# A change to a kernel

A Trainium2 kernel in Tile. Each change is traced through the code before it is run; then its result is given, and at the end why.

## The inputs

From the reference program:

~~~python
D_MODEL = 1024
BATCH = 1
SEQ = 256
DEPTH = 2
GRID_W = 64
CTX_LEN = 256
EPS = 1e-6
N_MOD = 6
ATTN_HEADS = 8
ATTN_KV_HEADS = 2
HEAD_DIM = 64
AXIS_DIM = HEAD_DIM // 2
ROPE_THETA = 10000.0
Q_BLOCK = 128
SSM_HEADS = 8
SSM_HEAD_DIM = 64
SSM_D_INNER = SSM_HEADS * SSM_HEAD_DIM
SSM_GROUPS = 2
SSM_STATE = 64
SSM_CONV_W = 3
SSM_CHUNK = 128
SSM_CONV_DIM = SSM_D_INNER + 2 * SSM_GROUPS * SSM_STATE
Q_DIM = ATTN_HEADS * HEAD_DIM
KV_DIM = ATTN_KV_HEADS * HEAD_DIM
IDX_K = Q_DIM
IDX_V = IDX_K + KV_DIM
IDX_Z = IDX_V + KV_DIM
IDX_XBC = IDX_Z + SSM_D_INNER
IDX_DT = IDX_XBC + SSM_CONV_DIM
IN_PROJ_DIM = IDX_DT + 2 * SSM_HEADS
MIX_OUT_DIM = Q_DIM + SSM_D_INNER
SC_CONV_W = 3
FFN_HIDDEN = -(-(8 * D_MODEL) // (3 * 256)) * 256
N_EVEN = (DEPTH + 1) // 2
N_ODD = DEPTH // 2
DEPTH_2 = 1
HG_HEADS = 4
HG_HEAD_DIM = 128
HG_WIDTH = HG_HEADS * HG_HEAD_DIM
DN_HEADS = 4
DN_HEAD_DIM = 128
DN_WIDTH = DN_HEADS * DN_HEAD_DIM
MIX_WIDTH = HG_WIDTH + DN_WIDTH
HG_CHUNK = 32
def setup_inputs(seed=0):
    out = dict(first_inputs(seed))
    for name, value in second_inputs(seed + 1).items():
        if name != "x":
            out[name + "_2"] = value
    return out
def setup_inputs(seed=0):
    import zlib
    import numpy as np
    out = dict(_drawn_inputs(seed))
    spreads = {}
    factors = {'ctx': 2.712,
     'hy_q_norm': 8.0,
     'hy_k_norm': 8.0,
     'hy_conv_b': 5.29,
     'hy_d_skip': 5.712,
     'hy_ssm_norm': 3.952,
     'ctx_2': 4.111,
     'c_ctx_2': 6.227,
     'norm1_w_2': 8.0,
     'norm2_w_2': 5.552,
     'hg_norm_w_2': 8.0,
     'dn_norm_w_2': 8.0,
     'b_group_2': 8.0,
     'b_expert_2': 53.019,
     'final_norm_w_2': 7.98}
    for name, (base, spread) in spreads.items():
        noise = np.random.default_rng([zlib.crc32(name.encode()), seed]).standard_normal(out[name].shape)
        drawn = base * np.exp(spread * noise) if base else spread * noise
        out[name] = jnp.asarray(drawn.astype(out[name].dtype))
    for name, factor in factors.items():
        out[name] = (out[name] * factor).astype(out[name].dtype)
    return out
~~~

## The kernel

This version passes the check below. Parts that the changes do not touch are left out, as marked.

~~~python
from contextlib import ExitStack
import numpy as np
import concourse.bass as bass
import concourse.tile as tile
from concourse import mybir
from concourse._compat import with_exitstack
F32 = mybir.dt.float32
F32R = mybir.dt.float32r
U32 = mybir.dt.uint32
I32 = mybir.dt.int32
AF = mybir.ActivationFunctionType
ALU = mybir.AluOpType
AX = mybir.AxisListType
PSUM = bass.MemoryType.PSUM
DRAM = bass.MemoryType.DRAM
P = 128
D = 1024
KT = D // P
EPS = 1e-6
_COLS = [
    ("c1", 8), ("c1c", 8), ("c2", 8), ("c2c", 8),
    ("nm0", 8), ("nm1", 8), ("nf0", 8), ("nf1", 8), ("n12", 8), ("n22", 8),
# ... lines 23 to 25 left out
_ROWS = [
# ... lines 27 to 29 left out
_CST = [
# ... lines 31 to 33 left out
def _offsets(spec):
    o, out = 0, {}
    for n, w in spec:
        out[n] = (o, w)
        o += w
    return out, o
_COFF, _CW = _offsets(_COLS)
_ROFF, _RW = _offsets(_ROWS)
_SOFF, _SW = _offsets(_CST)
_BIG = ["x", "ctx", "ctx_2", "ada_w", "ffn_w_gate", "ffn_w_up", "ffn_w_down", "hy_w_in", "hy_w_out",
        "sc_w_in", "sc_w_out", "w_mod_2", "w_in_2", "w_out_2", "w_gate_2", "w_up_2", "w_down_2"]
_SHAPES = {
# ... lines 46 to 55 left out
    def put(name, v):
        o, w = _SOFF[name]
        c[:, o:o + w] = np.asarray(v, np.float32).reshape(P, w)
# ... lines 59 to 88 left out
    def vec(v):
        return v.reshape(-1, P).T
    def mat(w):
        return w.reshape(KT, P, -1).transpose(1, 0, 2).reshape(P, -1)
# ... lines 93 to 119 left out
def tile_model(ctx: ExitStack, tc: tile.TileContext, aps: dict, out: bass.AP, dbg=None):
    nc = tc.nc
    stop = (dbg or {}).get("stop")
    cp = ctx.enter_context(tc.tile_pool(name="cp", bufs=1))
    ring = ctx.enter_context(tc.tile_pool(name="ring", bufs=1))
    sp = ctx.enter_context(tc.tile_pool(name="sp", bufs=2))
    dram = ctx.enter_context(tc.tile_pool(name="dram", bufs=1, space=DRAM))
    NRAW, NHL = 3, 3
    cols_sb = cp.tile([P, _CW], F32, name="cols_sb")
    rows_sb = cp.tile([P, _RW], F32, name="rows_sb")
    cst = cp.tile([P, _SW], F32, name="cst")
# ... lines 131 to 133 left out
    def col(n):
        o, w = _COFF[n]
        return cols_sb[:, o:o + w]
    def row(n):
        o, w = _ROFF[n]
        return rows_sb[:, o:o + w]
    def cs(n):
        o, w = _SOFF[n]
        return cst[:, o:o + w]
    ident, ones = cs("ident"), cs("ones")
# ... lines 144 to 146 left out
    def banks(**tags):
        pst.close()
        psum["pool"] = pst.enter_context(tc.tile_pool(name="ps" + "".join(tags), bufs=1, space=PSUM))
        psum["tags"] = tags
    banks(A=5, F=2, G=1)
    def bank(name="b", tag=None):
        t = tag or tagsel[0]
        return psum["pool"].tile([P, 512], F32, tag=t, name=name, bufs=psum["tags"][t])
    side = []
    rate = [1]
    def pool(name):
        return tc.tile_pool(name=name, bufs=1, side="right" if tagsel[0] == "F" else "left")
# ... lines 159 to 173 left out
    def drain():
        while side:
            pump()
    def mm(o, l, r, start=True, stop=True):
        nc.tensor.matmul(o, l, r, start=start, stop=stop)
    def mm3(o, l, r, start, stop):
        mm(o, l[0], r[0], start, False)
        mm(o, l[0], r[1], False, False)
        mm(o, l[1], r[0], False, stop)
    def f32(a):
        return a.bitcast(F32)
    cidx = [0]
    def evict(o, i):
        cidx[0] += 1
        if cidx[0] % 2:
            nc.scalar.copy(o, i)
        else:
            nc.vector.tensor_copy(o, i)
    def split_to(hi, lo, src):
        nc.scalar.copy(hi, src)
        nc.vector.tensor_sub(lo, src, f32(hi))
    def raw_tile(src, a, n):
        raw = ring.tile([P, 2048], F32, tag="raw", name="raw", bufs=NRAW)
        v = raw[:, :a * n].rearrange("p (a n) -> p a n", a=a)
        nc.sync.dma_start(v, src)
        return v
    def wsplit(raw, a, n):
        r = 1024 // n
        out = []
        for k0 in range(0, a, r):
            m = min(r, a - k0)
            hi = ring.tile([P, 1024], F32R, tag="whi", name="whi", bufs=NHL)
            lo = ring.tile([P, 1024], F32R, tag="wlo", name="wlo", bufs=NHL)
            hi = hi[:, :m * n].rearrange("p (a n) -> p a n", a=m)
            lo = lo[:, :m * n].rearrange("p (a n) -> p a n", a=m)
            split_to(hi, lo, raw[:, k0:k0 + m, :])
            out += [(hi[:, k, :], lo[:, k, :]) for k in range(m)]
        return out
    def wtile(src, a, n):
        r = wsplit(raw_tile(src, a, n), a, n)
        pump(rate[0])
        return r
    def wsrc(w, k0, nk, c0, n):
        return w[k0 * P:(k0 + nk) * P, c0:c0 + n].rearrange("(a p) n -> p a n", p=P)
    negh = cp.tile([P, 64], F32, name="negh")
    nc.gpsimd.memset(negh, -0.5)
    def rsq(o, i, scale, eps, shape=None):
        nc.gpsimd.tensor_scalar(o, i, scale, eps, op0=ALU.mult, op1=ALU.add)
        n = 1
        for s in o.shape[1:]:
            n *= s
        e = negh[:o.shape[0], :n]
        if len(o.shape) == 3:
            e = e.rearrange("p (a b) -> p a b", a=o.shape[1])
        nc.gpsimd.tensor_tensor(o, o, e, op=ALU.pow)
    csil = {}
    for s, (a, b) in (("1", ("c1", "c1c")), ("2", ("c2", "c2c"))):
        t = cp.tile([P, KT, 32], F32, name="csil" + s)
        nc.gpsimd.memset(t, 0.0)
        nc.scalar.activation(t[:, :, 0], col(a), AF.Silu)
        nc.scalar.activation(t[:, :, 1], col(b), AF.Silu)
        csil[s] = t
    MATS = [(aps["ada_w"][0], "1"), (aps["ada_w"][1], "1"), (aps["w_mod_2"], "2")]
    def run(g):
        try:
            while True:
                next(g)
        except StopIteration as e:
            return e.value
    def gemv(m, s):
        w, cn = MATS[m]
        o = bank("gv", "G")
        bs = sp.tile([4, 512], F32, tag="gvb", name="gvb", bufs=1)
        nc.gpsimd.dma_start(bs, aps["bias"][m, s])
        for kt in range(KT):
            raw = ring.tile([P, 2048], F32, tag="raw", name="raw", bufs=NRAW)
            nc.sync.dma_start(raw, w[kt * P:(kt + 1) * P, s * 2048:(s + 1) * 2048])
            for g in range(4):
                mm(o[32 * g:32 * g + 32, :], csil[cn][:, kt, :], raw[:, g * 512:(g + 1) * 512], kt == 0, False)
            yield
        for g in range(4):
            mm(o[32 * g:32 * g + 32, :], cs("sel")[:4, g * 32:(g + 1) * 32], bs, False, True)
        r = sp.tile([P, 512], F32, tag="gvr", name="gvr", bufs=1)
        nc.scalar.copy(r, o)
        return r
    def gv_cols(r, nr, name):
        t = bank()
        for j in range(4):
            nc.tensor.transpose(t[:, j * P:(j + 1) * P], r[:, j * P:(j + 1) * P], ident)
        v = t.rearrange("p (j g r) -> p r g j", j=4, g=4)
        outs = []
        for i in range(nr):
            c = cp.tile([P, 4, 4], F32, name=f"{name}_{i}")
            nc.vector.tensor_copy(c, v[:, i])
            outs.append(c.rearrange("p g j -> p (g j)"))
        return outs
    def gv_row(r, half, name):
        d = dram.tile([2, 512], F32, name=name + "_d")
        nc.gpsimd.dma_start(d, r[64 * half:64 * half + 33:32, :])
        return d
    def bc_row(d, gp):
        b = gp.tile([P, D], F32, name="gbc")
        nc.gpsimd.dma_start(b, d.rearrange("a b -> (a b)").unsqueeze(0).to_broadcast([P, D]))
        return b
    MOD = {}
    def need(k):
        while k not in MOD:
            pump()
        return MOD[k]
    def mods(m, parts):
        for i in parts:
            r = yield from gemv(m, i)
            if i == 0:
                MOD[f"c1_{m}"] = gv_cols(r, 1 if m == 1 else 2, f"ma{m}")
            elif i == 1:
                MOD[f"g1_{m}"] = gv_row(r, 0, f"g1_{m}")
                MOD[f"sh2_{m}"] = gv_cols(r, 1, f"mb{m}")[0][:, 8:16]
            else:
                MOD[f"sc2_{m}"] = gv_cols(r, 1, f"mc{m}")[0][:, 0:8]
                MOD[f"g2_{m}"] = gv_row(r, 1, f"g2_{m}")
    def acol(sc, nw, name):
        a = cp.tile([P, 8], F32, name=name)
        nc.vector.scalar_tensor_tensor(a, sc, 1.0, nw, op0=ALU.add, op1=ALU.mult)
        return a
    def rstd_of(x, np_):
        jk = np_.tile([P, D], F32, tag="junk", name="junk", bufs=1)
        ss = sp.tile([P, 1], F32, tag="ss", name="ss", bufs=4)
        nc.scalar.activation(jk, x, AF.Square, accum_out=ss)
        rs = sp.tile([P, 1], F32, tag="rs", name="rs", bufs=4)
        rsq(rs, ss, 1.0 / D, EPS)
        return rs
    def norm_mod(*args, **kw):
        run(norm_steps(*args, **kw))
    def norm_steps(xs, a, sh, hi, lo, off, src=None, xsplit=None):
        with pool("nrm") as np_:
            xn = []
            for b in range(2):
                n = np_.tile([P, D], F32, tag="xn", name="xn", bufs=2)
# ... lines 312 to 321 left out
            for k in range(KT):
# ... lines 323 to 325 left out
                h = np_.tile([P, 256], F32, tag="hf", name="hf", bufs=3)
# ... lines 327 to 331 left out
    X = [cp.tile([P, D], F32, name=f"x{b}") for b in range(2)]
    for b in range(2):
        nc.gpsimd.dma_start(X[b], aps["x"][b * P:(b + 1) * P, :])
    def residual(b, n, o, g, tp):
        t = tp.tile([P, 512], F32, tag="rt", name="rt", bufs=2)
        nc.vector.tensor_mul(t, o, g[:, n * 512:(n + 1) * 512])
        nc.vector.tensor_add(X[b][:, n * 512:(n + 1) * 512], X[b][:, n * 512:(n + 1) * 512], t)
    def out_proj(w, lh, ll, gd, first=None):
        with tc.tile_pool(name="op", bufs=1) as op:
# ... lines 341 to 351 left out
    def dump(name, ap):
        if dbg is not None and name in dbg:
            nc.gpsimd.dma_start(dbg[name], ap)
    def hybrid(begin):
        w = aps["hy_w_in"]
        with ExitStack() as stack:
            hp = stack.enter_context(tc.tile_pool(name="hy", bufs=1))
            proj = ExitStack()
            hh = proj.enter_context(tc.tile_pool(name="hyh", bufs=1))
            hi = hh.tile([P, KT, 512], F32R, name="h_hi")
            lo = hh.tile([P, KT, 512], F32R, name="h_lo")
            with tc.tile_pool(name="nrm0", bufs=1) as np_:
                xT = np_.tile([P, KT, 512], F32, name="xT")
                for s in range(2):
                    xn = []
                    for b in range(2):
                        n = np_.tile([P, D], F32, tag="xn", name="xn", bufs=4)
# ... lines 369 to 390 left out
            hs = proj.enter_context(tc.tile_pool(name="hys", bufs=1))
            sds = stack.enter_context(ExitStack())
            sd = sds.enter_context(tc.tile_pool(name="ssd", bufs=1, side="right"))
            xbc = [sd.tile([P, 512], F32, name=f"xbc{f}") for f in range(6)]
            def conv(f, o):
                cw = col("hcw").rearrange("p (f j) -> p f j", f=6)
                t = hs.tile([P, 512], F32, tag="rp", name="cv", bufs=3)
                nc.scalar.activation(t, o, AF.Identity, bias=col("hcb")[:, f:f + 1], scale=cw[:, f, 1:2])
                t2 = t.rearrange("p (s t) -> p s t", s=2)
                o2 = o.rearrange("p (s t) -> p s t", s=2)
                nc.vector.scalar_tensor_tensor(t2[:, :, 1:], o2[:, :, :255], cw[:, f, 0:1], t2[:, :, 1:],
                                               op0=ALU.mult, op1=ALU.add)
                nc.vector.scalar_tensor_tensor(t2[:, :, :255], o2[:, :, 1:], cw[:, f, 2:3], t2[:, :, :255],
                                               op0=ALU.mult, op1=ALU.add)
                nc.scalar.activation(xbc[f], t, AF.Silu)
            dwh = hs.tile([P, KT * 16], F32R, name="dwh")
            dwl = hs.tile([P, KT * 16], F32R, name="dwl")
# ... lines 408 to 412 left out
            dtT = sd.tile([16, 512], F32, name="dtT")
# ... lines 414 to 426 left out
            rope_c = hp.tile([P, 2, 2, 64], F32, name="rope_c")
            rope_s = hp.tile([P, 2, 2, 64], F32, name="rope_s")
# ... lines 429 to 435 left out
            gy = hp.tile([P, 4, 256], F32, name="gy")
            side.append(ssd(sd, xbc, dtT, gy))
            def rope(x, nh, i, b, dst):
                c = rope_c[:, i, b, :].unsqueeze(1).to_broadcast([P, nh, 64])
                s = rope_s[:, i, b, :].unsqueeze(1).to_broadcast([P, nh, 64])
                t = hs.tile([P, 512], F32, tag="rp", name="rp", bufs=3)
                t = t[:, :nh * 64].rearrange("p (h d) -> p h d", h=nh)
                nc.vector.tensor_mul(dst, x, c)
                nc.vector.tensor_mul(t[:, :, 0::2], x[:, :, 1::2], s[:, :, 0::2])
                nc.vector.tensor_mul(t[:, :, 1::2], x[:, :, 0::2], s[:, :, 1::2])
                nc.vector.tensor_add(dst, dst, t)
            v_sb = hp.tile([P, 4, P], F32, name="v_sb")
            kd = [hp.tile([P, 512], F32, name=f"kd{j}") for j in range(2)]
# ... lines 449 to 456 left out
            for b in range(4):
# ... lines 458 to 460 left out
                sq = hs.tile([P, 512], F32, tag="rp", name="sq", bufs=3)[:, :P].rearrange("p (h d) -> p h d", h=2)
                nc.scalar.activation(sq, kp, AF.Square)
                ss = hs.tile([P, 2], F32, tag="kss", name="kss", bufs=2)
                nc.vector.tensor_reduce(ss, sq, axis=AX.X, op=ALU.add)
                rk = hs.tile([P, 2], F32, tag="krs", name="krs", bufs=2)
                rsq(rk, ss, 1.0 / 64, EPS)
                kn = hs.tile([P, 2, 64], F32, tag="kn", name="kn", bufs=2)
                nc.vector.tensor_mul(kn, kp, rk.unsqueeze(2).to_broadcast([P, 2, 64]))
                k2 = hs.tile([P, 2, 2, 64], F32, tag="k2", name="k2", bufs=2)
# ... lines 470 to 480 left out
            qT = hp.tile([P, 4, 256], F32, name="qT")
            rq = hp.tile([P, 2, 8], F32, name="rq")
# ... lines 483 to 490 left out
            for b in range(2):
                qp = o[b].rearrange("p (h d) -> p h d", h=8)
                sq = hs.tile([P, 8, 64], F32, tag="rp", name="sq", bufs=3)
                nc.scalar.activation(sq, qp, AF.Square)
                ss = hs.tile([P, 8], F32, tag="qss", name="qss", bufs=2)
# ... lines 496 to 498 left out
                qr = hs.tile([P, 8, 64], F32, tag="qr", name="qr", bufs=2)
# ... lines 500 to 506 left out
            zs = hp.tile([P, 4, 256], F32, name="zs")
# ... lines 508 to 520 left out
            h2 = stack.enter_context(tc.tile_pool(name="h2", bufs=1))
            mt_hi = h2.tile([P, KT, 256], F32R, name="mt_hi")
            mt_lo = h2.tile([P, KT, 256], F32R, name="mt_lo")
            at = stack.enter_context(tc.tile_pool(name="at", bufs=1))
            def step(n):
                pump(n)
                if not side and not started:
                    sds.close()
                    started.append(True)
                    begin()
            started = []
            for b in range(2):
                po = bank("pv")
                for kv in range(2):
                    pt = at.tile([P, 4, 4, P], F32, tag="pt", name="pt", bufs=2)
                    for g in range(4):
# ... lines 537 to 540 left out
                        nb = at.tile([P, 1], F32, tag="nb", name="nb", bufs=4)
                        nc.vector.tensor_reduce(nb, s, axis=AX.X, op=ALU.max)
                        nc.vector.tensor_scalar(nb, nb, rq[:, b, h:h + 1], -1.0, op0=ALU.mult, op1=ALU.mult)
                        e = at.tile([P, 512], F32, tag="e", name="e", bufs=2)
                        l = at.tile([P, 1], F32, tag="l", name="l", bufs=4)
# ... lines 546 to 569 left out
            ss = hp.tile([P, 4], F32, name="gss")
# ... lines 571 to 582 left out
            def first(n):
                raw = ring.tile([P, 2048], F32, tag="raw", name="raw", bufs=NRAW)
                rv = raw.rearrange("p (a n) -> p a n", a=4)
                for kv in range(2):
                    nc.sync.dma_start(rv[64 * kv:64 * kv + 64],
                                      wo[kv * 256:(kv + 1) * 256, n * 512:(n + 1) * 512]
                                      .rearrange("(g d) n -> d g n", d=64))
                return wsplit(rv, 4, 512)
            out_proj(wo, mt_hi, mt_lo, need("g1_0"), first)
    def ssd(hp, xbc, dtT, gy):
# ... lines 593 to 595 left out
        x = hp.tile([P, 4, 16], F32, name="dtx")
        nc.vector.tensor_add(x, t[:, :64].rearrange("p (b c) -> p b c", b=4),
                             row("dtb").unsqueeze(1).to_broadcast([P, 4, 16]))
        dt = hp.tile([P, 4, 16], F32, name="dt")
        softplus(dt, x, hp, "dt")
        na = hp.tile([P, 16], F32, name="na")
        nc.scalar.activation(na, row("alog"), AF.Exp)
        da = hp.tile([P, 4, 16], F32, name="da")
# ... lines 604 to 618 left out
        cum = hp.tile([P, 4, 16], F32, name="cum")
        nc.vector.tensor_copy(cum, cv[:, 0])
        dec = hp.tile([P, 4, 16], F32, name="dec")
# ... lines 622 to 624 left out
        xt = hp.tile([P, 4, 512], F32, name="xt")
        bt = hp.tile([P, 4, P], F32, name="bt")
# ... lines 627 to 631 left out
        cb = hp.tile([P, 2, 2, P], F32, name="cb")
# ... lines 633 to 644 left out
        def states(dr, blks):
            o = bank("st")
            for i, b in enumerate(blks):
                xw = hp.tile([P, 8, 64], F32, tag="xw", name="xw", bufs=2)
                nc.vector.tensor_mul(xw, xt[:, b, :].rearrange("p (h d) -> p h d", h=8),
                                     dec[:, b, dr * 8:(dr + 1) * 8].unsqueeze(2).to_broadcast([P, 8, 64]))
                for g in range(2):
                    mm(o[64 * g:64 * g + 64, :256], bt[:, b, g * 64:(g + 1) * 64],
                       xw[:, 4 * g:4 * g + 4, :].rearrange("p h d -> p (h d)"), i == 0, i == len(blks) - 1)
            return o[:, :256].rearrange("p (h d) -> p h d", h=4)
        S = {}
        for dr in range(2):
            s0 = hp.tile([P, 4, 64], F32, name=f"s0_{dr}")
# ... lines 658 to 660 left out
        for dr in range(2):
            s1 = hp.tile([P, 4, 64], F32, name=f"s1_{dr}")
# ... lines 663 to 666 left out
        E = {}
        for j in range(4):
            G = {}
            for dr in range(2):
                e = hp.tile([P, 256], F32, tag=f"e{dr}", name="e", bufs=2)
                E[dr] = e
                for i in range(2):
# ... lines 674 to 678 left out
                    g = hp.tile([P, 2, P], F32, tag=f"g{dr}{i}", name="g", bufs=1)
# ... lines 680 to 691 left out
            for i in range(2):
# ... lines 693 to 696 left out
                for b in range(2):
                    m = hp.tile([P, P], F32, tag="mf", name="mf", bufs=2)
                    m2 = hp.tile([P, P], F32, tag="mb", name="mb", bufs=2)
# ... lines 700 to 713 left out
    def softplus(o, x, pool, name):
        t = pool.tile(list(x.shape), F32, name=name + "_sp")
        nc.scalar.activation(t, x, AF.Abs)
        nc.scalar.activation(t, t, AF.Exp, scale=-1.0)
        nc.scalar.activation(t, t, AF.Ln, bias=1.0)
        nc.vector.scalar_tensor_tensor(o, x, 0.0, t, op0=ALU.max, op1=ALU.add)
    def ffn(i, a, sh):
        wg, wu, wd = aps["ffn_w_gate"][i], aps["ffn_w_up"][i], aps["ffn_w_down"][i]
        with tc.tile_pool(name=f"ff{i}", bufs=1) as fp:
            hi = fp.tile([P, KT, 256], F32R, name="f_hi")
            lo = fp.tile([P, KT, 256], F32R, name="f_lo")
            norm_mod(X, a, sh, hi, lo, 0)
            with tc.tile_pool(name=f"fg{i}", bufs=1) as gp:
                ac = [gp.tile([P, D], F32, name=f"ac{b}") for b in range(2)]
# ... lines 728 to 748 left out
                for ci, (c0, n) in enumerate(chunks):
                    sl = []
                    for w in (wg, wu):
# ... lines 752 to 760 left out
                        for b in range(2):
                            if w is wg:
                                t = gp.tile([P, 512], F32, tag=f"sl{b}", name="sl", bufs=1)
# ... lines 764 to 769 left out
                    th = gp.tile([P, 4, 256], F32R, tag="th", name="th", bufs=2)
                    tl = gp.tile([P, 4, 256], F32R, tag="tl", name="tl", bufs=2)
# ... lines 772 to 779 left out
    def shortconv(a, sh, g1):
        w = aps["sc_w_in"]
        cw = col("scw").rearrange("p (f j) -> p f j", f=8)
        with tc.tile_pool(name="sc", bufs=1) as sc:
            hi = sc.tile([P, KT, 256], F32R, name="s_hi")
            lo = sc.tile([P, KT, 256], F32R, name="s_lo")
            mh = sc.tile([P, KT, 256], F32R, name="s_mh")
            ml = sc.tile([P, KT, 256], F32R, name="s_ml")
            norm_mod(X, a, sh, hi, lo, 0)
            for fg in range(4):
# ... lines 790 to 799 left out
                p = sc.tile([P, 2, 256], F32, tag="p", name="p", bufs=2)
                y = sc.tile([P, 2, 256], F32, tag="y", name="y", bufs=2)
# ... lines 802 to 815 left out
    def final(i):
        with tc.tile_pool(name=f"fn{i}", bufs=1) as fp:
            w = fp.tile([P, D], F32, name="fnw")
            nc.gpsimd.dma_start(w, aps["fn"][i:i + 1, :].to_broadcast([P, D]))
            for b in range(2):
                rs = rstd_of(X[b], fp)
                nc.vector.scalar_tensor_tensor(X[b], X[b], rs, w, op0=ALU.mult, op1=ALU.mult)
    def proj_tok(w, c0, hi, lo):
        o = [bank() for _ in range(2)]
        for k0 in (0, 4):
            wt = wtile(wsrc(w, k0, 4, c0, 512), 4, 512)
            for k in range(4):
                for b in range(2):
                    mm3(o[b], (hi[:, k0 + k, b * P:(b + 1) * P], lo[:, k0 + k, b * P:(b + 1) * P]), wt[k],
                        k0 + k == 0, k0 + k == KT - 1)
            yield
        return o
    def proj_T(w, c0, hi, lo):
        o = [bank() for _ in range(2)]
        for k0 in (0, 4):
            wt = wtile(wsrc(w, k0, 4, c0, 512), 4, 512)
            for k in range(4):
                for f in range(4):
                    mm3(o[f // 2][:, (f % 2) * 256:(f % 2 + 1) * 256],
                        (wt[k][0][:, f * P:(f + 1) * P], wt[k][1][:, f * P:(f + 1) * P]),
                        (hi[:, k0 + k, :], lo[:, k0 + k, :]),
                        k0 + k == 0 and f % 2 == 0, k0 + k == KT - 1 and f % 2 == 1)
            yield
        return [q.rearrange("p (f t) -> p f t", f=2) for q in o]
    def log_forget(f, lf, kf):
        nc.scalar.activation(lf, f, AF.Abs)
        nc.scalar.activation(lf, lf, AF.Exp, scale=-1.0)
        nc.scalar.activation(lf, lf, AF.Ln, bias=1.0)
        nc.vector.scalar_tensor_tensor(kf, f, 0.0, lf, op0=ALU.max, op1=ALU.add)
        nc.vector.scalar_tensor_tensor(lf, f, 0.0, lf, op0=ALU.min, op1=ALU.subtract)
        nc.scalar.activation(kf, kf, AF.Exp, scale=-1.0)
    def flat(t):
        return t.rearrange("p a b -> p (a b)")
    def hg_ctx(hi, lo, S):
        w = aps["w_in_2"]
        with pool("hgc") as hp:
            v = [hp.tile([P, 512], F32, name=f"v{b}") for b in range(2)]
# ... lines 858 to 860 left out
            for dr in range(2):
                lf = [hp.tile([P, 512], F32, tag=f"lf{b}", name="lf", bufs=1) for b in range(2)]
                kf = [hp.tile([P, 512], F32, tag=f"kf{b}", name="kf", bufs=1) for b in range(2)]
# ... lines 864 to 867 left out
                for b in range(2):
# ... lines 869 to 873 left out
                    e = hp.tile([P, 512], F32, tag="scr", name="e", bufs=2)
# ... lines 875 to 884 left out
    def hg_tiles(hp):
        def big(n):
            return hp.tile([P, 4, 256], F32, name=n)
        A, K = [[big(f"{n}{d}") for d in range(2)] for n in "AK"]
        v = [hp.tile([P, 512], F32, name=f"hv{b}") for b in range(2)]
        g = [hp.tile([P, 4, P], F32, name=f"hg{b}") for b in range(2)]
        return A, K, big("hq"), v, g
    def hg_raw(hi, lo, raw):
        w = aps["w_in_2"]
        A, K, q = raw[:3]
        for dr in range(2):
            o = yield from proj_T(w, 1536 + 512 * dr, hi, lo)
            for i in range(2):
                log_forget(flat(o[i]), flat(A[dr][:, 2 * i:2 * i + 2, :]), flat(K[dr][:, 2 * i:2 * i + 2, :]))
        o = yield from proj_T(w, 0, hi, lo)
        for i in range(2):
            nc.scalar.activation(q[:, 2 * i:2 * i + 2, :], o[i], AF.Silu)
    def hg_rest(hi, lo, raw):
        w = aps["w_in_2"]
        v, g = raw[3:]
        o = yield from proj_tok(w, 512, hi, lo)
        for b in range(2):
            nc.scalar.copy(v[b], o[b])
        o = yield from proj_tok(w, 1024, hi, lo)
        for b in range(2):
            nc.scalar.activation(flat(g[b]), o[b], AF.Silu)
            nc.gpsimd.tensor_mul(g[b], g[b], row("hgn").unsqueeze(1).to_broadcast([P, 4, P]))
    def hg_core(A, K, q, v, g, S, mh, ml, res):
        with tc.tile_pool(name="hgl", bufs=1) as hp:
            def big(n):
                return hp.tile([P, 4, 256], F32, tag=n, name=n, bufs=1)
            B = [big(f"B{d}") for d in range(2)]
            for dr in range(2):
                nc.gpsimd.memset(B[dr], 0.0)
            at = [hp.tile([P, 4, P], F32, name=f"at{c}") for c in range(2)]
            ax = [B[c][:, :, :P] for c in range(2)]
            def scores(kk, qq, cross=False):
                out = []
                for c in range(2):
                    o = bank("hs", "H")
                    for h in range(4):
                        s0 = ((1 - c) if cross else c) * P
                        mm(o[:, h * P:(h + 1) * P], kk[:, h, s0:s0 + P], qq[:, h, c * P:(c + 1) * P])
                    out.append(o.rearrange("p (h t) -> p h t", h=4))
                return out
# ... lines 930 to 935 left out
                def halves(t):
                    t = flat(t).rearrange("p (n s m) -> p n s m", s=2, m=m)
                    return t[:, :, 0, :], t[:, :, 1, :]
# ... lines 939 to 978 left out
    def head_norm(o, g, pre, sq, mh, ml, k0, c):
# ... lines 980 to 982 left out
        ss = sp.tile([P, 4], F32, tag="hns", name="hns", bufs=2)
# ... lines 984 to 992 left out
    def dn_conv(i, hi, lo, lat, res, dp, hp):
        cw = col("dcw").rearrange("p (f j) -> p f j", f=12)
        r = dp.tile([P, 4, 256], F32, tag="q" if i == 0 else "big", name=f"qkv{i}", bufs=1 if i == 0 else 2)
        po = yield from proj_T(aps["w_in_2"], 2560 + 512 * i, hi, lo)
        for j, o in enumerate(po):
            y = hp.tile([P, 2, 256], F32, tag="scr", name="cv", bufs=2)
            for f in range(2):
                c = cw[:, 4 * i + 2 * j + f, :]
                nc.scalar.activation(y[:, f, :], o[:, f, :], AF.Copy, scale=c[:, 4:5])
                if lat:
                    yv = y[:, f, :].rearrange("p (r c) -> p r c", r=4)
                    ov = o[:, f, :].rearrange("p (r c) -> p r c", r=4)
                else:
                    yv, ov = y[:, f:f + 1, :], o[:, f:f + 1, :]
                nr, ncl = yv.shape[1:]
                for a in range(3):
                    for b in range(3):
                        dr, dc = a - 1, b - 1
                        if (dr, dc) == (0, 0) or (dr != 0 and not lat):
                            continue
                        r0, r1 = max(0, -dr), nr - max(0, dr)
                        c0, c1 = max(0, -dc), ncl - max(0, dc)
                        yy = yv[:, r0:r1, c0:c1]
                        nc.vector.scalar_tensor_tensor(
                            yy, ov[:, r0 + dr:r1 + dr, c0 + dc:c1 + dc], c[:, 3 * a + b:3 * a + b + 1], yy,
                            op0=ALU.mult, op1=ALU.add)
            nc.scalar.activation(r[:, 2 * j:2 * j + 2, :], y, AF.Silu)
        res["qkv"[i]] = r
    def dn_gates(hi, lo, res, dp, hp):
        wh = hp.tile([P, KT * 16], F32R, name="abh")
        wl = hp.tile([P, KT * 16], F32R, name="abl")
        split_to(wh, wl, col("abw"))
        o = bank("abT")
        for k in range(KT):
            mm3(o[:16, :256], (wh[:, k * 16:(k + 1) * 16], wl[:, k * 16:(k + 1) * 16]),
                (hi[:, k, :], lo[:, k, :]), k == 0, k == KT - 1)
        abT = dp.tile([16, 256], F32, name="abT")
        nc.scalar.copy(abT, o[:16, :256])
        res["ab"] = abT
    def dn_core(res, S, lat, dp, both):
        def wait(k):
            while k not in res:
                yield "idle"
        with pool("dn") as hp:
# ... lines 1037 to 1041 left out
            x = hp.tile([P, 2, 16], F32, name="gx")
            nc.vector.tensor_scalar(x[:, :, :8], tv[:, :, :8], -1.0, None, op0=ALU.mult)
            nc.vector.tensor_add(x[:, :, 8:], tv[:, :, 8:], row("ddtb").unsqueeze(1).to_broadcast([P, 2, 8]))
            sx = hp.tile([P, 2, 16], F32, name="gsx")
            softplus(sx, x, hp, "gs")
            be = hp.tile([P, 2, 8], F32, name="be")
            nc.scalar.activation(be, sx[:, :, :8], AF.Exp, scale=-1.0)
            na = hp.tile([P, 8], F32, name="na")
            nc.scalar.activation(na, row("dalog"), AF.Exp)
            la = hp.tile([P, 2, 8], F32, name="la")
# ... lines 1052 to 1061 left out
            dec = hp.tile([P, 3, 2, 8], F32, name="dec")
            nc.scalar.activation(dec, cv, AF.Exp)
            nbe = hp.tile([P, 2, 8], F32, name="nbe")
            nc.vector.tensor_scalar(nbe, be, -1.0, None, op0=ALU.mult)
            def sc(name):
                return hp.tile([P, 4, P], F32, tag="s", name=name, bufs=3)
            def bc(v):
                return v.unsqueeze(2).to_broadcast([P, 4, P])
            yield from wait("k")
            knT = hp.tile([P, 4, 256], F32, tag="kv", name="knT", bufs=1)
            V, KN = {}, {}
            for c in range(2):
# ... lines 1074 to 1080 left out
                ss = hp.tile([P, 4], F32, tag="kss", name="kss", bufs=2)
                nc.vector.tensor_reduce(ss, sq, axis=AX.X, op=ALU.add)
                rsq(ss, ss, 1.0, EPS)
                KN[c] = hp.tile([P, 4, P], F32, name=f"kn{c}")
# ... lines 1085 to 1091 left out
            if lat:
# ... lines 1093 to 1099 left out
                rq = hp.tile([P, 8], F32, name="rq2")
# ... lines 1101 to 1104 left out
            Y, AT, WT, A, Q = {}, {}, {}, {}, {}
            def decays(gx, c, dr):
                lb = sc("lb")
                for h in range(4):
                    n = dr * 4 + h
                    nc.gpsimd.tensor_scalar(lb[:, h, :], cs(("ls", "us")[dr]), la[:, c, n:n + 1], None, op0=ALU.mult)
                rb = bank("rb")
                for h in range(4):
                    mm(rb[:, h * P:(h + 1) * P], lb[:, h, :], cs(("ui", "li")[dr]))
                nc.scalar.activation(flat(gx), rb, AF.Exp)
            def setup(c):
                tk = slice(c * P, (c + 1) * P)
                G = {}
# ... lines 1118 to 1124 left out
                for dr in range(2):
                    a = hp.tile([P, 4, P], F32, tag="a", name="a", bufs=4 if both else 2)
# ... lines 1127 to 1132 left out
                    y = hp.tile([P, 4, P], F32, name=f"Y{c}{dr}")
# ... lines 1134 to 1137 left out
                    Q[c, dr] = hp.tile([P, 4, P], F32, tag="Q", name="Q", bufs=4 if both else 2)
                    nc.gpsimd.memset(Q[c, dr], 0.0)
                    yield
            def attention(c):
                tk = slice(c * P, (c + 1) * P)
                kp = bank("qk")
                for h in range(4):
                    mm(kp[:, h * P:(h + 1) * P], knT[:, h, tk], res["q"][:, h, tk])
                for dr in range(2):
                    gx = AT[c, dr] = hp.tile([P, 4, P], F32, tag="aQ"[c], name="att", bufs=4 if both else 2)
                    decays(gx, c, dr)
                    nc.vector.tensor_mul(flat(gx), flat(gx), kp)
                    nc.gpsimd.tensor_mul(gx, gx, cs(("ui", "li")[dr]).unsqueeze(1).to_broadcast([P, 4, P]))
                    yield
            def half(t, m, i):
                return t.rearrange("p h (n s m) -> p h n s m", s=2, m=m)[:, :, :, i, :]
            def join(cs_, lv):
                m = 1 << lv
                gs = [(c, dr) for c in cs_ for dr in range(2)]
                T = {}
                for g in gs:
                    T[g] = hp.tile([P, 4, P], F32, tag="T", name="T", bufs=4 if both else 2)
                    if m <= 32:
                        nc.vector.transpose(flat(T[g]), flat(Y[g]))
                    else:
                        t = bank()
                        for h in range(4):
                            nc.tensor.transpose(t[:, h * P:(h + 1) * P], Y[g][:, h, :], ident)
                        nc.scalar.copy(half(T[g], m, g[1]), half(t.rearrange("p (h t) -> p h t", h=4), m, g[1]))
                yield
                for g in gs:
                    qp = bank("qp")
                    for h in range(4):
                        mm(qp[:, h * 64:(h + 1) * 64], A[g][:, h, :], half(T[g][:, h:h + 1, :], m, g[1]))
                    nc.scalar.copy(half(Q[g], m, g[1]), qp[:, :256].rearrange("p (h n m) -> p h n m", h=4, m=m))
                yield
                for g in gs:
                    dy = bank("dy")
                    for h in range(4):
                        mm(dy[:, h * 64:(h + 1) * 64], Q[g][:, h, :], half(Y[g][:, h:h + 1, :], m, 1 - g[1]))
                    msk = cs("xm")[:, lv * P:(lv + 1) * P].bitcast(U32).unsqueeze(1).to_broadcast([P, 4, P])
                    nc.vector.copy_predicated(half(Y[g], m, 1 - g[1]), half(msk, m, 1 - g[1]),
                                              dy[:, :256].rearrange("p (h n m) -> p h n m", h=4, m=m))
                yield
            def weights(c):
                wt = dp.tile([P, 8, P], F32, tag="big", name="wT", bufs=2)
                WT[c] = wt
                for dr in (0, 1) if lat else (1 - c,):
                    kb = sc("kb")
                    nc.vector.tensor_mul(kb, KN[c], bc(dec[:, 0, c, dr * 4:dr * 4 + 4]))
                    t = bank("wT")
                    for h in range(4):
                        mm(t[:, h * P:(h + 1) * P], kb[:, h, :], Y[c, dr][:, h, :])
                    nc.scalar.activation(flat(wt[:, 4 * dr:4 * dr + 4, :]), t, AF.Copy, scale=-1.0)
                    yield
            for cc in ((0, 1),) if both else ((0,), (1,)):
# ... lines 1194 to 1201 left out
            vt = hp.tile([P, 8, P], F32, tag="kv", name="vt", bufs=1)
# ... lines 1203 to 1210 left out
            O = {}
            for step in range(2):
                for dr in range(2):
# ... lines 1214 to 1222 left out
                    for h in range(4):
                        e = slice(h * P, (h + 1) * P)
                        mm(vp[:, e], Y[c, dr][:, h, :], V[c][:, h, :], True, zero)
                        if not zero:
                            mm(vp[:, e], WT[c][:, 4 * dr + h, :], S[:, dr, h, :], False, True)
                    vn = sc("vn")
                    nc.vector.tensor_mul(vn, vp.rearrange("p (h e) -> p h e", h=4), bc(be[:, c, n]))
                    yield
                    if lat:
                        qs = bank("qs")
                        for h in range(4):
                            mm(qs[:, h * P:(h + 1) * P], res["q"][:, h, tk], S[:, dr, h, :])
                        if step == 0:
                            O[c] = hp.tile([P, 4, P], F32, tag="T", name="o", bufs=4 if both else 2)
                            nc.vector.tensor_mul(O[c], qs.rearrange("p (h e) -> p h e", h=4), bc(dec[:, 0, c, n]))
                        else:
                            for h in range(4):
                                nc.vector.scalar_tensor_tensor(O[c][:, h, :], qs[:, h * P:(h + 1) * P],
# ... lines 1241 to 1243 left out
                        for h in range(4):
                            mm(po[:, h * P:(h + 1) * P], AT[c, dr][:, h, :], vn[:, h, :])
                        nc.vector.tensor_add(flat(O[c]), flat(O[c]), po)
                        yield
                        if step == 1:
                            continue
                    su = bank("su")
                    for h in range(4):
# ... lines 1252 to 1265 left out
    def mixer2_ctx(Shg, Sdn, a, sh):
        with pool("m2c") as dp:
            res = {}
            with pool("m2ch") as hp:
                hi = hp.tile([P, KT, 256], F32R, name="c_hi")
                lo = hp.tile([P, KT, 256], F32R, name="c_lo")
                yield from norm_steps(None, a, sh, hi, lo, 0, src=aps["ctx_2"])
                yield from hg_ctx(hi, lo, Shg)
                with pool("m2cs") as sp_:
                    dn_gates(hi, lo, res, dp, sp_)
                    for i in (1, 2):
                        yield from dn_conv(i, hi, lo, False, res, dp, sp_)
            yield from dn_core(res, Sdn, False, dp, False)
    def mixer2(Shg, Sdn, a, sh):
        w = aps["w_in_2"]
        with tc.tile_pool(name="m2", bufs=1) as mp, tc.tile_pool(name="m2d", bufs=1, side="right") as dp:
            zg = [dp.tile([P, 4, P], F32, name=f"zg{b}") for b in range(2)]
            hi = mp.tile([P, KT, 256], F32R, name="l_hi")
            lo = mp.tile([P, KT, 256], F32R, name="l_lo")
            norm_mod(X, a, sh, hi, lo, 0)
            res = {}
            with tc.tile_pool(name="hgr", bufs=1) as rp:
                with tc.tile_pool(name="m2s", bufs=1) as hv:
                    run(dn_conv(1, hi, lo, True, res, dp, hv))
                    dn_gates(hi, lo, res, dp, hv)
                    side.append(dn_core(res, Sdn, True, dp, False))
                    rate[0] = 2
                    run(dn_conv(0, hi, lo, True, res, dp, hv))
                    raw = hg_tiles(rp)
                    run(hg_raw(hi, lo, raw))
                    run(dn_conv(2, hi, lo, True, res, dp, hv))
                side.append(hg_core(*raw, Shg, hi, lo, res))
                rate[0] = 3
                run(hg_rest(hi, lo, raw))
                po = run(proj_tok(w, 4096, hi, lo))
                for b, o in enumerate(po):
                    nc.scalar.activation(flat(zg[b]), o, AF.Silu)
                    nc.gpsimd.tensor_mul(zg[b], zg[b], row("dnn").unsqueeze(1).to_broadcast([P, 4, P]))
                res["zg"] = zg
                res["done"] = hi, lo
                drain()
            dump("d_mh", f32(hi).rearrange("p k t -> p (k t)"))
            dump("d_ml", f32(lo).rearrange("p k t -> p (k t)"))
            out_proj(aps["w_out_2"], hi, lo, MOD["g1_2"])
    def route(lg, rp):
        def small(n, name):
            return rp.tile([P, 2, n], F32, name=name)
        def b4(v):
            return v.to_broadcast([P, 2, 4])
        iota4 = cs("iota")[:, :4].unsqueeze(1).to_broadcast([P, 2, 4])
        def first_max(v, name):
            m, oh, c, i = small(1, name + "m"), small(4, name + "o"), small(4, name + "c"), small(1, name + "i")
            nc.vector.tensor_reduce(m[:, :, 0], v, axis=AX.X, op=ALU.max)
            nc.vector.tensor_tensor(oh, v, b4(m), op=ALU.is_equal)
            nc.vector.scalar_tensor_tensor(c, oh, -1024.0, iota4, op0=ALU.mult, op1=ALU.add)
            nc.vector.tensor_reduce(i[:, :, 0], c, axis=AX.X, op=ALU.min)
            nc.vector.tensor_tensor(oh, c, b4(i), op=ALU.is_equal)
            return m, oh
# ... lines 1324 to 1332 left out
        tm = rp.tile([P, 2, 4, 4], F32, name="tm")
# ... lines 1334 to 1360 left out
    def moe(a, sh, gd):
        with tc.tile_pool(name="moe", bufs=1) as mp:
            g2 = bc_row(gd, mp)
            xs = [(mp.tile([P, D], F32R, name=f"xh{b}"), mp.tile([P, D], F32R, name=f"xl{b}")) for b in range(2)]
            pos = [mp.tile([P, 2, 16], F32, name=f"pos{i}") for i in range(2)]
            cnt = mp.tile([P, 1], I32, name="cnt")
            with tc.tile_pool(name="rt", bufs=1) as rp:
                hi = rp.tile([P, KT, 256], F32R, name="r_hi")
                lo = rp.tile([P, KT, 256], F32R, name="r_lo")
                norm_mod(X, a, sh, hi, lo, 0, xsplit=xs)
                wh = rp.tile([P, KT * 20], F32R, name="rwh")
                wl = rp.tile([P, KT * 20], F32R, name="rwl")
# ... lines 1373 to 1377 left out
                lT = rp.tile([20, 256], F32, name="lT")
# ... lines 1379 to 1382 left out
                lg = rp.tile([P, 2, 20], F32, name="lg")
# ... lines 1384 to 1386 left out
                gate = mp.tile([P, 2, 16], F32, name="gates")
# ... lines 1388 to 1398 left out
                cm = rp.tile([P, 1], F32, name="cm")
# ... lines 1400 to 1405 left out
    def experts(p, xs, pos, gate, a, sh, g2):
        with tc.tile_pool(name=f"ex{p}", bufs=1) as mp:
# ... lines 1408 to 1410 left out
            def gather(pr):
                ohs = []
                for b in range(2):
                    oh = mp.tile([P, 2, P], F32R, tag=f"oh{b}", name="oh", bufs=2)
# ... lines 1415 to 1418 left out
                xh = mp.tile([P, KT, 256], F32R, tag="xgh", name="xgh", bufs=2)
                xl = mp.tile([P, KT, 256], F32R, tag="xgl", name="xgl", bufs=2)
                for k2 in range(KT // 2):
# ... lines 1422 to 1428 left out
                    h = mp.tile([P, 2, 256], F32, tag="xgf", name="xgf", bufs=2)
# ... lines 1430 to 1438 left out
                ohT = mp.tile([P, 2, 256], F32R, tag="ohT", name="ohT", bufs=2)
# ... lines 1440 to 1444 left out
                gs = mp.tile([P, 2], F32, tag="gs", name="gs", bufs=2)
                nc.vector.tensor_copy(gs, t[:, :2])
                return xh, xl, ohT, gs
            def down(e, th, tl, ohT, gs):
                i = e % 2
                for nh in range(2):
# ... lines 1451 to 1454 left out
                    yh = mp.tile([P, 512], F32R, tag="yh", name="yh", bufs=2)
                    yl = mp.tile([P, 512], F32R, tag="yl", name="yl", bufs=2)
# ... lines 1457 to 1461 left out
            for e in range(16):
# ... lines 1463 to 1465 left out
                sl = mp.tile([P, 512], F32, tag="sl", name="sl", bufs=2)
# ... lines 1467 to 1480 left out
                th = mp.tile([P, 4, P], F32R, tag="th", name="th", bufs=2)
                tl = mp.tile([P, 4, P], F32R, tag="tl", name="tl", bufs=2)
# ... lines 1483 to 1490 left out
    def stopped(s):
        if stop != s:
            return False
        drain()
        for b in range(2):
            nc.sync.dma_start(out[b * P:(b + 1) * P, :], X[b])
        return True
    def gemvs():
        yield from mods(0, (1, 2))
        if stop != "hy":
            yield from mods(2, (0,))
            yield from mods(1, (0, 1, 2))
            yield from mods(2, (1, 2))
    def context(S):
        while "c1_2" not in MOD:
            yield "idle"
        c = MOD["c1_2"][1]
        yield from mixer2_ctx(*S, acol(c[:, 8:16], col("n12"), "a2c"), c[:, 0:8])
    states = ctx.enter_context(ExitStack())
    S = []
    def begin():
        sp_ = states.enter_context(tc.tile_pool(name="states", bufs=1, side="right"))
        S.extend(sp_.tile([P, 2, 4, P], F32, name=n) for n in ("Shg", "Sdn"))
        side.append(gemvs())
        if stop not in ("hy", "ffn0", "sc", "ffn1", "fn1"):
            side.append(context(S))
        rate[0] = 2
    hybrid(begin)
# ... lines 1519 to 1532 left out
    banks(A=4, F=2, H=2)
# ... lines 1534 to 1538 left out
    if stopped("mx2"):
        return
    states.close()
    banks(A=4, U=2, F=2)
    moe(acol(MOD["sc2_2"], col("n22"), "a2m"), MOD["sh2_2"], MOD["g2_2"])
# ... lines 1544 to 1546 left out
def _build(nc, packed, dbg=None):
    args = {n: nc.dram_tensor(f"in_{n}_dram", a.shape, F32, kind="ExternalInput").ap() for n, a in packed.items()}
    o = nc.dram_tensor("out_0_dram", (256, D), F32, kind="ExternalOutput").ap()
    with tile.TileContext(nc) as tc:
        tile_model(tc, args, o, dbg)
def kernel(**inputs):
    import concourse.bacc as _bacc
    from concourse.bass_utils import run_bass_kernel_spmd as _run
    packed = _pack(inputs)
    nc = _bacc.Bacc("TRN2", target_bir_lowering=False, num_devices=1)
    _build(nc, packed)
    r = _run(nc, [{f"in_{n}_dram": a for n, a in packed.items()}], core_ids=[0])
    return r.results[0]["out_0_dram"].reshape(1, 256, D)
~~~

## The check

Each version is built for the chip and then run in the instruction-level simulator with its race detector on. The run must end, and the outputs must be finite and agree with the reference within bounds. A version can fail by a data race, a semaphore race, a deadlock, NaN or inf, wrong values, a read of memory that it has not written, or a refusal by the build. The simulator fills memory that was never written with NaN and refuses most reads of bytes that still belong to an earlier tile. Tile gives a tile its slot at its first write; tiles of one tag take their slots in the order in which the code first writes them, while other ready work may be reordered; a deadlock over slots is found when the kernel is built.

## Change 1, to the kernel above

~~~diff
--- before.py
+++ after.py
@@ -226,9 +226,14 @@
         if len(o.shape) == 3:
             e = e.rearrange("p (a b) -> p a b", a=o.shape[1])
         nc.gpsimd.tensor_tensor(o, o, e, op=ALU.pow)
+    states = ctx.enter_context(ExitStack())
+    stp = states.enter_context(tc.tile_pool(name="states", bufs=1, side="right"))
+    S = [stp.tile([P, 2, 4, P], F32, name=n) for n in ("Shg", "Sdn")]
+    gvs = ctx.enter_context(ExitStack())
+    gvp = gvs.enter_context(tc.tile_pool(name="gv", bufs=1, side="right"))
     csil = {}
     for s, (a, b) in (("1", ("c1", "c1c")), ("2", ("c2", "c2c"))):
-        t = cp.tile([P, KT, 32], F32, name="csil" + s)
+        t = gvp.tile([P, KT, 32], F32, name="csil" + s)
         nc.gpsimd.memset(t, 0.0)
         nc.scalar.activation(t[:, :, 0], col(a), AF.Silu)
         nc.scalar.activation(t[:, :, 1], col(b), AF.Silu)
@@ -243,7 +248,7 @@
     def gemv(m, s):
         w, cn = MATS[m]
         o = bank("gv", "G")
-        bs = sp.tile([4, 512], F32, tag="gvb", name="gvb", bufs=1)
+        bs = gvp.tile([4, 512], F32, tag="gvb", name="gvb", bufs=1)
         nc.gpsimd.dma_start(bs, aps["bias"][m, s])
         for kt in range(KT):
             raw = ring.tile([P, 2048], F32, tag="raw", name="raw", bufs=NRAW)
@@ -253,7 +258,7 @@
             yield
         for g in range(4):
             mm(o[32 * g:32 * g + 32, :], cs("sel")[:4, g * 32:(g + 1) * 32], bs, False, True)
-        r = sp.tile([P, 512], F32, tag="gvr", name="gvr", bufs=1)
+        r = gvp.tile([P, 512], F32, tag="gvr", name="gvr", bufs=1)
         nc.scalar.copy(r, o)
         return r
     def gv_cols(r, nr, name):
@@ -1156,7 +1161,7 @@
                 gs = [(c, dr) for c in cs_ for dr in range(2)]
                 T = {}
                 for g in gs:
-                    T[g] = hp.tile([P, 4, P], F32, tag="T", name="T", bufs=4 if both else 2)
+                    T[g] = hp.tile([P, 4, P], F32, tag="T", name="T", bufs=2)
                     if m <= 32:
                         nc.vector.transpose(flat(T[g]), flat(Y[g]))
                     else:
@@ -1233,7 +1238,7 @@
                         for h in range(4):
                             mm(qs[:, h * P:(h + 1) * P], res["q"][:, h, tk], S[:, dr, h, :])
                         if step == 0:
-                            O[c] = hp.tile([P, 4, P], F32, tag="T", name="o", bufs=4 if both else 2)
+                            O[c] = hp.tile([P, 4, P], F32, tag="T", name="o", bufs=2)
                             nc.vector.tensor_mul(O[c], qs.rearrange("p (h e) -> p h e", h=4), bc(dec[:, 0, c, n]))
                         else:
                             for h in range(4):
@@ -1288,7 +1293,7 @@
                 with tc.tile_pool(name="m2s", bufs=1) as hv:
                     run(dn_conv(1, hi, lo, True, res, dp, hv))
                     dn_gates(hi, lo, res, dp, hv)
-                    side.append(dn_core(res, Sdn, True, dp, False))
+                    side.append(dn_core(res, Sdn, True, dp, True))
                     rate[0] = 2
                     run(dn_conv(0, hi, lo, True, res, dp, hv))
                     raw = hg_tiles(rp)
@@ -1506,11 +1511,7 @@
             yield "idle"
         c = MOD["c1_2"][1]
         yield from mixer2_ctx(*S, acol(c[:, 8:16], col("n12"), "a2c"), c[:, 0:8])
-    states = ctx.enter_context(ExitStack())
-    S = []
     def begin():
-        sp_ = states.enter_context(tc.tile_pool(name="states", bufs=1, side="right"))
-        S.extend(sp_.tile([P, 2, 4, P], F32, name=n) for n in ("Shg", "Sdn"))
         side.append(gemvs())
         if stop not in ("hy", "ffn0", "sc", "ffn1", "fn1"):
             side.append(context(S))
@@ -1530,6 +1531,7 @@
     if stopped("ffn1"):
         return
     drain()
+    gvs.close()
     banks(A=4, F=2, H=2)
     final(0)
     if stopped("fn1"):
@@ -1547,7 +1549,7 @@
 def _build(nc, packed, dbg=None):
     args = {n: nc.dram_tensor(f"in_{n}_dram", a.shape, F32, kind="ExternalInput").ap() for n, a in packed.items()}
     o = nc.dram_tensor("out_0_dram", (256, D), F32, kind="ExternalOutput").ap()
-    with tile.TileContext(nc) as tc:
+    with tile.TileContext(nc, schedule_with_timeline_sim=True) as tc:
         tile_model(tc, args, o, dbg)
 def kernel(**inputs):
     import concourse.bacc as _bacc
~~~

### Trace

1. The diff, hunk by hunk.
 - After `rsq`: pool `states` (right side) opens early with `Shg` and `Sdn`, each 2\*4\*128\*4 = 4096 B per partition. Pool `gv` (right) opens on top of it. `csil1` and `csil2` (8\*32\*4 = 1024 B each) move from `cp` to `gvp`.
 - `gemv`: `gvb` (2048 B) and `gvr` (2048 B) move from `sp` to `gvp`, still `bufs=1`.
 - `join`: tag `T` goes from `bufs=4 if both else 2` to `bufs=2`. The `O[c]` tile, same tag, changes likewise.
 - `mixer2`: the last argument of `dn_core`, `both`, goes from False to True.
 - `begin` and the lines before it: the late opening of `states` and the late fill of `S` go.
 - After `drain()` behind ffn1: `gvs.close()`.
 - `_build`: `schedule_with_timeline_sim=True`.

2. Do the moved pools nest on the right side? The order is `states`, `gv`, then `ssd` from `sds`, which `step` closes before `begin()`. The side pools of `mixer2_ctx` open after that and close inside their generators. `drain()` runs `while side`, so all of them are gone before `gvs.close()`. Pool `gv` is then on top of `states`, and `m2d` opens later over `states` alone. `states.close()` comes after mixer2. The nesting holds on the printed lines.

3. Does anything use a `gvp` tile after the close? `csil`, `gvb` and `gvr` are read in `gemv`, `gv_cols` and `gv_row`. All of these run before the close: from `gemvs()`, a side generator finished by that `drain()`, or, for `mods(0, (0,))`, earlier in `hybrid`. What outlives it is held elsewhere: `gv_cols` writes `c` from `cp`, and `gv_row` writes a `dram` tile. The DMA out of `r` is an accessor of `r`, so the release waits for it. Closed.

4. Are the names bound? `S` is now a list of two tiles made before `hybrid(begin)`, and `context(S)` unpacks it with `*S`. `ssd` has its own local `S = {}` and its own `def states`, which shadow harmlessly. `ctx.enter_context(ExitStack())` has the same form as before. Who writes `Shg` and `Sdn` first is in `hg_ctx` and the tail of `dn_core`, partly left out. The diff moves only the allocation, not a write.

5. Space. During `hybrid` the right side holds 8192 B more than before; the 6144 B of `gv` merely came out of `cp` and `sp`. In mixer2 the `dn` pool grows by two slots each of tags `a` and `Q`, 4\*2048 = 8192 B, against 6144 B freed by `gvs.close()`. The widths in `_COLS`, `_ROWS` and `_CST` are left out, so no total can be formed.

6. Now `both=True`. The loop is `for cc in ((0, 1),) if both else ((0,), (1,))`, whose body is left out. With `both`, `cs_` is (0, 1) and `gs` = (0,0), (0,1), (1,0), (1,1), four entries. The passing code had two entries per call and two `T` slots. Now there are four `T` tiles over two slots. Is each third tile able to get its slot?

7. Levels with m <= 32. The writes are `nc.vector.transpose(flat(T[g]), flat(Y[g]))` on VectorE.
 - T0 and T1 take slots 0 and 1. T2 waits for T0's release, that is for the four matmuls of `qp0` reading `half(T[g]...)`.
 - In the code `qp0` comes after T2 and T3, but on TensorE, with operands A0 and T0. Its bank is the next one of its tag; no bank is taken by the transposes here.
 - So `qp0` can be scheduled ahead of T2's write. Then T0 frees, T2 is written, `qp1` frees T1, T3 is written.
 These levels get through because other ready work may be reordered.

8. The level with m > 32, which is `lv` = 6, m = 64: a 128-wide block joined by doubling needs it, and the `else` branch exists for it. Here each g takes a PSUM bank as well: `t = bank()`, four `nc.tensor.transpose` into it, then `nc.scalar.copy(half(T[g], m, g[1]), ...)`. Which tag does `bank()` use? It is `tagsel[0]`. `pump` is left out, but `pool` puts its tiles on the right side when `tagsel[0] == "F"`, which marks side work. For mixer2 the banks are `banks(A=4, F=2, H=2)`, and H is named explicitly in `hg_core`. So `dn_core`, a side generator, has two F banks.

9. Walk of that level. F-bank first writes come in the order t0, t1, t2, t3, qp0, qp1, qp2, qp3.
 - t0 goes to bank slot 0 and is copied to T0 (T slot 0). t1 goes to bank slot 1 and is copied to T1 (T slot 1). Both banks free.
 - t2 takes bank slot 0. Its only reader is the copy to T2. T2's first write is that copy, and it needs a T slot. Both are held by T0 and T1.
 - t3 takes bank slot 1. Its reader is the copy to T3, behind T2 in the tag order.
 - T0 is released only after the `qp0` matmuls, `mm(qp[...], A[g][:, h, :], half(T[g][:, h:h + 1, :], m, g[1]))`. `qp0` needs an F bank, and its first write comes after those of t2 and t3.
 - The two banks are held by t2 and t3, which wait for the copies, which wait for a T slot, which waits for `qp0`, which waits for a bank.
 The cycle is closed: t2's bank → copy to T2 → release of T0 → `qp0` → t2's bank.

10. Could reordering avoid it? `qp0` would have to be written before t2 or t3, but tiles of one tag are first written in code order, and all eight are tag F. Could another tile free a bank? The only holders are t2 and t3. With four slots of `T` the copies to T2 and T3 would have gone ahead. With `both` False there is no third T tile. If the side work used the four A banks, `qp0` could reuse t0's bank; nothing printed suggests this, and `pool`'s test on "F" speaks against it.

11. The other tags under `both`. Tag `a` has 4 slots for the four A tiles, and `Q` has 4. `att` uses `"aQ"[c]`, two tiles in each tag, after the A and Q tiles have had their last readers in the joins. `O[0]` and `O[1]` take two T slots and are both live, which fits 2. `sc` has 3 slots with short lives. No second fault here.

12. Operands. No new instruction kind or dtype appears. The gemv matmul still reads fp32 from SBUF. The flag in `TileContext` alters the schedule's timing model; no printed line shows more, and it cannot lift the order of first writes within a tag.

13. Weighing. The pool moves nest and keep their readers inside. The space sum is open, with 8192 B of growth in `hybrid`, so a refusal for space is a lesser possibility. The cycle at m = 64 between the two T slots and the two F banks is there on every schedule and would be found when the kernel is built. The forecast is a slot deadlock.

Verdict before the run: it deadlocks (chance of passing: 6 in 100).

### Result

The version deadlocked.

~~~text
DeadlockException: Deadlock detected!
Tile lb_9809 (needed by I-9810, InstTensorScalarPtr from kernel.py::1115) is waiting for a slot of tag 's' of pool 'dn' (bufs=3); all of that tag's slots are held by lb_9762, lb_9776, lb_9795.
Tile T_9601 (needed by I-9607, InstTensorCopy from kernel.py::1171) is waiting for a slot of tag 'T' (without tag= or offset=, a tile's tag is its name) of pool 'dn' (bufs=2); all of that tag's slots are held by T_9587, T_9594.
Tile raw_10488 (needed by I-10489, InstDMACopy from kernel.py::198) is waiting for a slot of tag 'raw' (without tag= or offset=, a tile's tag is its name) of pool 'ring' (bufs=3); all of that tag's slots are held by raw_10066, raw_10108, raw_10142.
Tile whi_10072 (needed by I-10074, InstTensorCopy from kernel.py::193) is waiting for a slot of tag 'whi' (without tag= or offset=, a tile's tag is its name) of pool 'ring' (bufs=3); all of that tag's slots are held by whi_10034, whi_10038, whi_10068.
Tile kk_9716 (needed by I-9717, InstActivation from kernel.py::987) is waiting for a slot of tag 'kk' (without tag= or offset=, a tile's tag is its name) of pool 'hgl' (bufs=1); all of that tag's slots are held by kk_9660.
Tile b_9668 (needed by I-9669, InstMatmult from kernel.py::995) is waiting for a slot of tag 'F' of pool 'psAFH' (bufs=2); all of that tag's slots are held by b_9602, b_9609.
If the tiles on a line above must be live at the same time, raise bufs= for their tag or give some of them another tag.
  line 1559, in kernel: _build(nc, packed)
  line 1552, in _build: with tile.TileContext(nc, schedule_with_timeline_sim=True) as tc:
~~~

## Trying a fix

Step 9 found it: T_9601 is T2, T_9587 and T_9594 are T0 and T1, and b_9602 and b_9609 are t2 and t3; the other lines stall behind them. Each `qp` must be written before the next pair; four `T` slots would cost 4096 B.

~~~diff
--- before.py
+++ after.py
@@ -1170,11 +1170,9 @@
                             nc.tensor.transpose(t[:, h * P:(h + 1) * P], Y[g][:, h, :], ident)
                         nc.scalar.copy(half(T[g], m, g[1]), half(t.rearrange("p (h t) -> p h t", h=4), m, g[1]))
-                yield
-                for g in gs:
                     qp = bank("qp")
                     for h in range(4):
                         mm(qp[:, h * 64:(h + 1) * 64], A[g][:, h, :], half(T[g][:, h:h + 1, :], m, g[1]))
                     nc.scalar.copy(half(Q[g], m, g[1]), qp[:, :256].rearrange("p (h n m) -> p h n m", h=4, m=m))
-                yield
+                    yield
                 for g in gs:
                     dy = bank("dy")
~~~

Each g now finishes t, T, qp and Q before the next g starts, so T2's slot and every F bank wait only on earlier instructions. Yields per level become five with four entries and stay three with two. No space is added. Remaining risks are the left-out callers, the `big` slots as the interleaving of side work shifts, and the new schedule option. A pass is likely. Chance of passing: 83 in 100.

The patched version passed the check.

The run confirms that finishing `T`, `qp` and `Q` for one entry before the next lets the build and check through; the patched version was not run on a chip. The patch cures the fault and keeps the whole change. It gives up the grouping of all transposes before the first `qp`. "Each `qp` must be written before the next pair" is too strong: `qp0` between t2 and t3 would find a bank. Raising `bufs` of `T` is another place; it was not run.

## Why change 1 failed

The deciding rule, from the check's text, is that tiles of one tag are first written in code order. It holds for the F banks as well as for `T`, so a `qp` tile that comes later in the code cannot pass t2 and t3. In the kernel before the change, `both` False gave `gs` two entries, so no third `T` tile was wanted before the `qp` matmuls.

On a chip. The build stops while the instructions are being ordered, so no program exists and nothing reaches a chip.

The trace in hindsight. The forecast of a slot deadlock was right, and step 9 decided it.

Step 9's list "F-bank first writes come in the order t0, t1, t2, t3, qp0" is right in its relative order but not complete: `b_9668`, a tile of interleaved work, comes between the transposes' banks and the `qp` tiles. The cycle stands, since `qp0` is still behind the two held banks.

Step 8 inferred tag F from `pool` with `pump` left out; the message's `psAFH` (bufs=2) settles it. Step 7's view that levels m <= 32 get through fits the copy that the message names. Step 11 rested on left-out lines for the order of attention and joins; the patched version shows no second failure. Step 5's space doubt is settled by that pass, since the patch adds and removes no tile.

To carry over. When a change lets a loop create more tiles of a tag than it has slots, check whether the sources of the blocked writes already hold all slots of another tag, such as the PSUM banks here, and whether the readers that would free the first tag's slots need a slot of that other tag later in code order.
